# A change to a kernel

A Trainium2 kernel in Tile for eight cores. Each change is traced through the code before it is run; then its result is given, and at the end why.

## The inputs

From the reference program:

~~~python
D_MODEL = 1024
BATCH = 1
SEQ = 1024
DEPTH = 1
N_HEADS = 8
HEAD_DIM = 64
ATTN_WIDTH = N_HEADS * HEAD_DIM
IDX_HEADS = 8
IDX_DIM = 64
TOPK_MAX = 256
Q_BLOCK = 64
POOL_WIDTH = D_MODEL - ATTN_WIDTH
POOL_WINDOWS = (2, 4, 8, 16)
N_POOL_GROUPS = len(POOL_WINDOWS)
POOL_GROUP_DIM = POOL_WIDTH // N_POOL_GROUPS
D_FF = -(-8 * D_MODEL // (3 * 256)) * 256
ROPE_THETA = 10000.0
LN_EPS = 1e-5
ALPHA = (2.0 * DEPTH) ** 0.25
BETA = (8.0 * DEPTH) ** -0.25
N_MOD = 6
IN_SPLITS = (ATTN_WIDTH, ATTN_WIDTH, ATTN_WIDTH, POOL_WIDTH,
             IDX_HEADS * IDX_DIM, IDX_DIM, IDX_HEADS)
W_IN_COLS = sum(IN_SPLITS)
kernel_name = "hymba_dsa_pool_deepnorm_adaln"
_drawn_inputs = setup_float32
def setup_float32(seed: int = 0) -> dict:
    key = jax.random.key(0)
    ks = jax.random.split(key, 16)
    f32 = jnp.float32
    x = jax.random.normal(ks[0], (BATCH, SEQ, D_MODEL), f32)
    c = jax.random.normal(ks[1], (BATCH, D_MODEL), f32)
    w_mod = jax.random.normal(ks[2], (DEPTH, D_MODEL, N_MOD * D_MODEL), f32) * (0.5 * D_MODEL ** -0.5)
    b_mod = 0.02 * jax.random.normal(ks[3], (DEPTH, N_MOD * D_MODEL), f32)
    col_scale = np.concatenate([
        np.full(ATTN_WIDTH, 1.0), np.full(ATTN_WIDTH, 1.0),
        np.full(ATTN_WIDTH, BETA), np.full(POOL_WIDTH, BETA),
        np.full(IDX_HEADS * IDX_DIM, 1.0), np.full(IDX_DIM, 1.0), np.full(IDX_HEADS, 1.0)
    ]).astype(np.float32) * (D_MODEL ** -0.5)
    w_in = jax.random.normal(ks[4], (DEPTH, D_MODEL, W_IN_COLS), f32) * jnp.asarray(col_scale)
    w_pool = jax.random.normal(ks[5], (DEPTH, N_POOL_GROUPS, POOL_GROUP_DIM, POOL_GROUP_DIM), f32) * (POOL_GROUP_DIM ** -0.5)
    pool_scale = 1.0 + 0.1 * jax.random.normal(ks[6], (DEPTH, POOL_WIDTH), f32)
    w_o = jax.random.normal(ks[7], (DEPTH, D_MODEL, D_MODEL), f32) * (BETA * D_MODEL ** -0.5)
    ln1_g = 1.0 + 0.02 * jax.random.normal(ks[8], (DEPTH, D_MODEL), f32)
    ln1_b = 0.02 * jax.random.normal(ks[9], (DEPTH, D_MODEL), f32)
    w_gate = jax.random.normal(ks[10], (DEPTH, D_MODEL, D_FF), f32) * (D_MODEL ** -0.5)
    w_up = jax.random.normal(ks[11], (DEPTH, D_MODEL, D_FF), f32) * (BETA * D_MODEL ** -0.5)
    w_down = jax.random.normal(ks[12], (DEPTH, D_FF, D_MODEL), f32) * (BETA * D_FF ** -0.5)
    ln2_g = 1.0 + 0.02 * jax.random.normal(ks[13], (DEPTH, D_MODEL), f32)
    ln2_b = 0.02 * jax.random.normal(ks[14], (DEPTH, D_MODEL), f32)
    return {"x": x, "c": c, "w_mod": w_mod, "b_mod": b_mod, "w_in": w_in,
            "w_pool": w_pool, "pool_scale": pool_scale, "w_o": w_o,
            "ln1_g": ln1_g, "ln1_b": ln1_b, "w_gate": w_gate, "w_up": w_up,
            "w_down": w_down, "ln2_g": ln2_g, "ln2_b": ln2_b}
def setup_float32(seed=0):
    import zlib
    import numpy as np
    out = dict(_drawn_inputs(seed))
    spreads = {}
    factors = {'b_mod': 8.0,
     'pool_scale': 8.0,
     'ln1_g': 8.841,
     'ln1_b': 8.357,
     'ln2_g': 7.54,
     'ln2_b': 7.87}
    for name, (base, spread) in spreads.items():
        noise = np.random.default_rng([zlib.crc32(name.encode()), seed]).standard_normal(out[name].shape)
        drawn = base * np.exp(spread * noise) if base else spread * noise
        out[name] = __import__('jax').numpy.asarray(drawn.astype(out[name].dtype))
    for name, factor in factors.items():
        out[name] = (out[name] * factor).astype(out[name].dtype)
    return out
def setup_inputs():
    return {k: jnp.asarray(v).astype(jnp.bfloat16) for k, v in setup_float32(0).items()}
~~~

## The kernel

This version passes the check below.

~~~python
import numpy as np
import ml_dtypes
import concourse.bass as bass
from concourse import mybir
from concourse.libnrt import PhysicalAddress, get_dma_mask_from_physical, logical_to_physical_core_id
from concourse.kernels.custom_comms.operand import DstId, remote_transfer
from statistics import NormalDist
from contextlib import ExitStack, contextmanager
BF = mybir.dt.bfloat16
F32 = mybir.dt.float32
I16 = mybir.dt.int16
I32 = mybir.dt.int32
A = mybir.AluOpType
AF = mybir.ActivationFunctionType
AX = mybir.AxisListType
ET = mybir.EngineType
RG = [list(range(8))]
ALPHA = 2.0 ** 0.25
EPS = 1e-5
WINS = (2, 4, 8, 16)
BW = 8192
NIT = 8
def input_shard_spec():
    return {}
def _tables():
    bf = ml_dtypes.bfloat16
    pool = np.zeros((8, 128, 2, 512), np.float32)
    cap = np.zeros((8, 128, 1024), np.float32)
    csT = np.zeros((8, 128, 2, 128), np.float32)
    row = np.zeros((8, 128, 5), np.float32)
    nd = NormalDist()
    inv = 10000.0 ** (-np.arange(0, 64, 2) / 64.0)
    for r in range(8):
        tok = np.array([128 * j + 16 * r + i for j in range(8) for i in range(16)])
        prev = tok - 16
        for g, w in enumerate(WINS):
            for a in range(128):
                t = tok[a]
                cnt = min(t + 1, w)
                d = t - tok
                pool[r, :, 0, g * 128 + a] = ((d >= 0) & (d < w)) / cnt - (d == 0)
                d = t - prev
                pool[r, :, 1, g * 128 + a] = ((d >= 0) & (d < w) & (prev >= 0) & (d <= 16) & (tok // 128 == t // 128)) / cnt
        pool[r, :, 0, :] *= np.tile((tok[:, None] // 128 == tok[None, :] // 128), (1, 4))
        cap[r] = np.where(np.arange(1024)[None, :] <= tok[:, None], 32768.0, -32768.0)
        ang = tok[None, :] * inv[np.arange(128) % 32][:, None]
        csT[r, :, 0, :] = np.cos(ang)
        csT[r, :, 1, :] = np.sin(ang)
        for a, t in enumerate(tok):
            n = t + 1
            row[r, a, 0] = nd.inv_cdf(1 - min(256, 0.995 * n) / n) if n > 256 else 0.0
            row[r, a, 1] = 1.0 if n > 256 else 0.0
            row[r, a, 2] = 0.0 if n > 256 else -32768.0
            row[r, a, 4] = 1.0 / (8000.0 if 256 < n < 266 else 16000.0 if 256 < n < 292 else 32000.0)
            row[r, a, 3] = 0.0 if n > 256 else 2048.0
    rot = np.zeros((128, 128), np.float32)
    for m in range(128):
        b, d = m // 64 * 64, m % 64
        if d < 32:
            rot[b + d + 32, m] = -1.0
        else:
            rot[b + d - 32, m] = 1.0
    ident = np.zeros((128, 2, 128), np.float32)
    ident[:, 0] = np.eye(128)
    ident[:, 1] = rot
    i24 = np.tile(np.arange(1, 25, dtype=np.float32)[None, None], (8, 128, 1))
    return (pool.astype(bf), cap.astype(bf), csT.astype(bf), ident.astype(bf),
            np.concatenate([row, i24], 2).astype(np.float32))
def kernel(tc, ins, outs):
    nc = tc.nc
    t_pool, t_cap, t_cs, t_id, t_row = _tables()
    T_pool = nc.inline_tensor(t_pool, name="t_pool")
    T_cap = nc.inline_tensor(t_cap, name="t_cap")
    T_cs = nc.inline_tensor(t_cs, name="t_cs")
    T_id = nc.inline_tensor(t_id, name="t_id")
    T_row = nc.inline_tensor(t_row, name="t_row")
    x_d = ins["x"][0]
    wmod_d = ins["w_mod"][0].rearrange("(k p) n -> p k n", p=128)
    win_d = ins["w_in"][0].rearrange("(k p) n -> p k n", p=128)
    ld = nc.sync.dma_start
    la = nc.scalar.dma_start
    mm = nc.tensor.matmul
    V, S, G = nc.vector, nc.scalar, nc.gpsimd
    st = ExitStack()
    with st:
        P = st.enter_context(tc.sbuf_pool(name="P", bufs=1))
        ps = st.enter_context(tc.psum_pool(name="ps", bufs=1))
        st.enter_context(tc.manual_schedule(engines={ET.PE, ET.Activation, ET.DVE, ET.Pool, ET.SP}))
        def bank(shape=(128, 512), dt=F32):
            return ps.tile(list(shape), dt, name="mm", tag="mm", bufs=5)
        def w8(name, shape):
            return P.tile(list(shape), BF, name=name, tag="W8", bufs=9)
        def t_(name, shape, dt=BF, **kw):
            return P.tile(list(shape), dt, name=name, **kw)
        cT = t_("cT", [128, 8])
        la(out=cT[:], in_=ins["c"][0].rearrange("(k p) -> p k", p=128))
        ident = t_("ident", [128, 2, 128])
        w_ia = t_("w_ia", [128, 8, 584], tag="wia", bufs=1)
        for k in range(2):
            la(out=w_ia[:, k, :], in_=win_d[:, k, 2048:2632])
        la(out=ident[:], in_=T_id[:, :, :])
        pid = nc.sync.partition_id()
        def wm_tile(n):
            return P.tile([128, 8, 256], BF, name=n, tag="wm", bufs=2)
        brow = t_("brow", [1, 3, 256])
        hb = pid % 2
        goff = pid * 256 + 2048 + (pid // 4) * 2048
        def ld_mod(t, i, off):
            for k in range(0, 8, 2):
                ld(out=t[:, k:k + 2, :], in_=wmod_d[:, k:k + 2, bass.ds(off, 256)])
            ld(out=brow[:, i, :], in_=ins["b_mod"][0:1, bass.ds(off, 256)])
        def ld_win(t, c0, n=512):
            for k in range(8):
                ld(out=t[:, k, :], in_=win_d[:, k, c0:c0 + n])
        wmA = wm_tile("wmA")
        ld_mod(wmA, 0, pid * 256)
        x_own = t_("x_own", [128, 1024])
        xj = x_d.rearrange("(j q) d -> j q d", q=128)
        for k in range(2):
            ld(out=x_own[:, 512 * k:512 * k + 512], in_=xj[:, bass.ds(pid * 16, 16), 512 * k:512 * k + 512])
        cs = t_("cs", [128, 2, 128])
        for k in range(2, 8):
            ld(out=w_ia[:, k, :], in_=win_d[:, k, 2048:2632])
        ld(out=cs[:], in_=T_cs[bass.ds(pid, 1), :, :, :].rearrange("o p a b -> (o p) a b"))
        w_k, w_v, w_q, w_u = [w8(n, (128, 8, 512)) for n in ("w_k", "w_v", "w_q", "w_u")]
        ld_win(w_k, 512)
        rowt = t_("rowt", [128, 29], F32)
        ld(out=rowt[:], in_=T_row[bass.ds(pid, 1), :, :].rearrange("o p a -> (o p) a"))
        cap = t_("cap", [128, 1024], tag="e6", bufs=1)
        wmG = wm_tile("wmG")
        ld_mod(wmG, 1, goff)
        for k in range(2):
            ld(out=cap[:, 512 * k:512 * k + 512], in_=T_cap[bass.ds(pid, 1), :, 512 * k:512 * k + 512].rearrange("o p a -> (o p) a"))
        ld_win(w_q, 0)
        wo = t_("wo", [128, 8, 1024])
        wo_d = ins["w_o"][0].rearrange("(k p) n -> p k n", p=128)
        def ld_wo(ks, by_half):
            for a, b in [(a, b) for a in (range(2) if by_half else ks) for b in (ks if by_half else range(2))]:
                for k, s in (((b, a) if by_half else (a, b)),):
                    ld(out=wo[:, k, 512 * s:512 * s + 512], in_=wo_d[:, k, 512 * s:512 * s + 512])
        x_prev = t_("x_prev", [128, 1024], tag="e2", bufs=1)
        xo = x_d[112:1008, :].rearrange("(j q) d -> j q d", q=128)
        ptab = t_("ptab", [128, 2, 512], tag="e3", bufs=1)
        for k in range(2):
            c = slice(512 * k, 512 * k + 512)
            ld(out=x_prev[0:16, c], in_=x_d[bass.ds(((pid + 7) % 8) * 16, 16), c])
            ld(out=x_prev[16:128, c], in_=xo[:, bass.ds(pid * 16, 16), c])
            ld(out=ptab[:, k, :], in_=T_pool[bass.ds(pid, 1), :, k, :].rearrange("o p b -> (o p) b"))
        ld_win(w_v, 1024)
        wpool = t_("wpool", [128, 4, 128])
        psc = t_("psc", [128, 4])
        gTb = t_("gTb", [128, 2, 8])
        gb = t_("gb", [128, 4, 1024])
        wmB = wm_tile("wmB")
        ld_mod(wmB, 2, pid * 256 + 3072)
        ld(out=psc[:], in_=ins["pool_scale"][0].rearrange("(g d) -> d g", d=128))
        ld_win(w_u, 1536)
        ld(out=wpool[:], in_=ins["w_pool"][0].rearrange("g c d -> c g d"))
        ld_wo((4, 5, 6, 7), True)
        ld_wo((0, 1, 2, 3), False)
        for i, n in enumerate(("ln1_g", "ln1_b")):
            ld(out=gTb[:, i, :], in_=ins[n][0].rearrange("(k p) -> p k", p=128))
        kA = w8("kA", (128, 8, 4, 128))
        hp = w8("hp", (128, 8, 512))
        wgd = ins["w_gate"][0].rearrange("(k p) n -> p k n", p=128)
        wud = ins["w_up"][0].rearrange("(k p) n -> p k n", p=128)
        wdd = ins["w_down"][0].rearrange("(m p) n -> p m n", p=128)
        NT = (4, 4, 3)
        wg, wu, wd = [], [], []
        def ld_ffn():
            for i, n in enumerate(NT):
                wg.append(w8(f"wg{i}", (128, 8, 128 * n)))
                wu.append(w8(f"wu{i}", (128, 8, 128 * n)))
                for t, d in ((wg[i], wgd), (wu[i], wud)):
                    w = 1 if i < 2 else 2
                    for k in range(0, 8, w):
                        ld(out=t[:, k:k + w, :], in_=d[:, k:k + w, bass.ds(hb * 1408 + 512 * i, 128 * n)])
                if i == 0:
                    for e, nm in enumerate(("ln1_g", "ln1_b")):
                        ld(out=gb[:, e, :], in_=ins[nm][0:1, :].broadcast_to([128, 1024]))
            for i, n in enumerate(NT):
                wd.append(w8(f"wd{i}", (128, n, 1024)))
                for m in range(n):
                    ld(out=wd[i][:, m, :], in_=wdd[:, bass.ds(hb * 11 + 4 * i + m, 1), :].rearrange("p o n -> p (o n)"))
            for i, n in enumerate(("ln2_g", "ln2_b")):
                ld(out=gb[:, 2 + i, :], in_=ins[n][0:1, :].broadcast_to([128, 1024]))
        @contextmanager
        def gather(dst, src, pat, **sizes):
            with tc.collective(replica_groups=RG, shared_outs=[dst], sems=1) as cc:
                (rs,) = cc.sems
                n = cc.remote_dma_broadcast_einops(dst, src, remote_sem=rs, repeat=pat, sizes=sizes or None)
                yield
                cc.wait_inc(rs, n, acquire=[dst])
        def allgather(dst, src, pat, **sizes):
            with gather(dst, src, pat, **sizes):
                pass
        konst = t_("konst", [128, 2], F32)
        epst = konst[:, 0:1]
        G.memset(epst, EPS / ALPHA ** 2)
        zw = t_("zw", [128, 512], tag="rl", bufs=4)
        G.memset(zw[:], 0.0)
        hp5 = konst[:, 1:2]
        G.memset(hp5, 0.5)
        good = t_("good", [128, 12])
        gdf = t_("gdf", [128, 12], F32)
        one9 = t_("one9", [128, 1])
        G.memset(one9[:], 1.0)
        one1 = t_("one1", [1, 128])
        G.memset(one1[:], 1.0)
        ridx = t_("ridx", [128, 1024], F32)
        iqZ = t_("iqZ", [128, 8, 128], tag="e1", bufs=1)
        iqB = t_("iqB", [128, 4, 128])
        dgB = t_("dgB", [128, 4, 128])
        for z in (iqZ, iqB, dgB):
            G.memset(z[:], 0.0)
        G.iota(ridx[:], pattern=[[-1, 1024]], base=1024, channel_multiplier=0, allow_small_or_imprecise_dtypes=True)
        pT = P.tile([128, 8, 8, 128], BF, name="pT", tag="big16")
        for j in range(1, 8):
            G.memset(pT[:, j, :, 0:16 * j], 0.0)
        vA = t_("vA", [128, 8, 8, 65])
        vn = t_("vn", [128, 8, 65])
        G.memset(vn[:, :, 64:65], 1.0)
        sc = t_("sc", [128, 3, 8], F32)
        scb = t_("scb", [128, 8])
        S.activation(out=sc[:, 0, :], in_=cT[:], func=AF.Exp, scale=-1.0)
        V.tensor_scalar(out=sc[:, 1, :], in0=sc[:, 0, :], scalar1=1.0, scalar2=None, op0=A.add)
        V.reciprocal(out=sc[:, 2, :], in_=sc[:, 1, :])
        V.tensor_tensor(out=scb[:], in0=sc[:, 2, :], in1=cT[:], op=A.mult)
        scbb = t_("scbb", [128, 8, 128])
        def warm(n):
            pz = bank()
            for _ in range(n):
                mm(pz[:], lhsT=zw[:, 0:128], rhs=zw[:], start=True, stop=True)
        def mod_cols(w, i, dst, ev):
            pm = bank()
            mod_mm(w, i, pm)
            mine = t_(f"mine{i}", [128, 2], F32)
            ev(mine[:], pm[:, 0:2])
            allgather(dst[:], mine[:], "R p f -> S p R f")
        def mod_mm(w, i, pm):
            for c in range(2):
                for k in range(8):
                    mm(pm[:, c:c + 1], lhsT=w[:, k, 128 * c:128 * c + 128], rhs=scb[:, k:k + 1], start=k == 0, stop=False)
                mm(pm[:, c:c + 1], lhsT=brow[:, i, 128 * c:128 * c + 128], rhs=one1[:, 0:1], start=False, stop=True)
        S.copy(scbb[:], scb[:].unsqueeze(2).broadcast_to([128, 8, 128]))
        warm(9)
        modT = t_("modT", [128, 8, 2], F32)
        mod_cols(wmA, 0, modT, V.tensor_copy)
        mT = modT[:].rearrange("p r c -> p (r c)")
        warm(3)
        ptr = [ps.tile([128, 1024], BF, name="ptr", tag="tr"), bank((128, 1024), BF)]
        for a in range(2):
            for k in range(4):
                nc.tensor.transpose(ptr[a][:, 128 * k:128 * k + 128], x_own[:, 512 * a + 128 * k:512 * a + 128 * k + 128], ident[:, 0, :])
        warm(4)
        s1p = t_("s1p", [128, 8], F32)
        V.tensor_scalar(out=s1p[:], in0=mT[:, 8:16], scalar1=1.0, scalar2=None, op0=A.add)
        hT = t_("hT", [128, 8, 128], tag="e5", bufs=1)
        for k in range(4):
            V.tensor_scalar(out=hT[:, k, :], in0=ptr[0][:, 128 * k:128 * k + 128], scalar1=s1p[:, k:k + 1], scalar2=mT[:, k:k + 1], op0=A.mult, op1=A.add)
            S.activation(out=hT[:, 4 + k, :], in_=ptr[1][:, 128 * k:128 * k + 128], func=AF.Identity, scale=s1p[:, 4 + k:5 + k], bias=mT[:, 4 + k:5 + k])
        ikw = t_("ikw", [128, 8, 2, 64], tag="e0", bufs=1)
        for k in range(0, 8, 2):
            V.tensor_copy(ikw[:, k:k + 2, :, :], w_ia[:, k:k + 2, 512:576].unsqueeze(2).broadcast_to([128, 2, 2, 64]))
        def proj(wf, ntile, nm):
            pq = bank()
            for m in range(ntile):
                for k in range(8):
                    mm(pq[:, 128 * m:128 * m + 128], lhsT=wf(k, m), rhs=hT[:, k, :], start=k == 0, stop=k == 7)
            n = 128 * ntile
            raw = t_(nm + "_raw", [128, ntile, 128], tag="raw", bufs=2)
            S.copy(raw[:].rearrange("p m t -> p (m t)"), pq[:, :n])
            return raw
        def rot(raw, ntile):
            pr = bank()
            mm(pr[:, :128 * ntile], lhsT=ident[:, 1, :], rhs=raw[:].rearrange("p m t -> p (m t)"), start=True, stop=True)
            return pr[:, :128 * ntile].rearrange("p (m t) -> p m t", t=128)
        def combine(E, raw, pr, ntile, nm, dst):
            t1 = t_(nm + "_t1", [128, ntile, 128], tag="rt1", bufs=2)
            t2 = t_(nm + "_t2", [128, ntile, 128], tag="rt2", bufs=2)
            E.tensor_tensor(out=t1[:], in0=raw[:], in1=cs[:, 0:1, :].broadcast_to([128, ntile, 128]), op=A.mult)
            E.tensor_tensor(out=t2[:], in0=pr, in1=cs[:, 1:2, :].broadcast_to([128, ntile, 128]), op=A.mult)
            E.tensor_tensor(out=dst[:], in0=t1[:], in1=t2[:], op=A.add)
        cnt = t_("cnt", [128, 9], F32)
        G.memset(cnt[:, 0:1], 2048.0)
        stt = t_("stt", [128, NIT, NIT + 1], F32)
        steps = [BW / 4.0 / 2.0 ** i for i in range(NIT)]
        for i in range(NIT):
            G.memset(stt[:, i, 0:1], -sum(steps[:i + 1]) if i < NIT - 1 else -sum(steps[:i]))
            G.memset(stt[:, :, i + 1], 2.0 * steps[i])
        ikT = t_("ikT", [128, 1, 128])
        ik_raw = proj(lambda k, m: ikw[:, k, :, :].rearrange("p a d -> p (a d)"), 1, "ik")
        pqi2 = [bank((128, 256)) for _ in range(2)]
        def iq_tiles(ms):
            for m in ms:
                for k in range(8):
                    mm(pqi2[m // 2][:, 128 * (m % 2):128 * (m % 2) + 128], lhsT=w_ia[:, k, 128 * m:128 * m + 128], rhs=hT[:, k, :], start=k == 0, stop=k == 7)
        iq_tiles((0,))
        ik_pr = rot(ik_raw, 1)
        combine(V, ik_raw, ik_pr, 1, "ik", ikT)
        ikA = t_("ikA", [128, 8, 128], tag="e7", bufs=1)
        allgather(ikA[:], ikT[:, 0, :], "R p f -> S p R f")
        iq_tiles((1,))
        iq_raw = t_("iq_raw", [128, 4, 128], tag="raw", bufs=2)
        iqv = iqZ[:].rearrange("p (m a) t -> p m a t", a=2)
        def iq_copy(c):
            S.copy(iq_raw[:, 2 * c:2 * c + 2, :].rearrange("p m t -> p (m t)"), pqi2[c][:])
        def iq_finish(c):
            m0 = 2 * c
            pr = bank((128, 256))
            mm(pr[:], lhsT=ident[:, 1, :], rhs=iq_raw[:, m0:m0 + 2, :].rearrange("p m t -> p (m t)"), start=True, stop=True)
            t1 = t_(f"iqt1{c}", [128, 2, 128], tag="rt1", bufs=2)
            t2 = t_(f"iqt2{c}", [128, 2, 128], tag="rt2", bufs=2)
            V.tensor_tensor(out=t1[:], in0=iq_raw[:, m0:m0 + 2, :], in1=cs[:, 0:1, :].broadcast_to([128, 2, 128]), op=A.mult)
            V.tensor_tensor(out=t2[:], in0=pr[:].rearrange("p (m t) -> p m t", t=128), in1=cs[:, 1:2, :].broadcast_to([128, 2, 128]), op=A.mult)
            for a in range(2):
                p = slice(64 * a, 64 * a + 64)
                V.tensor_tensor(out=iqv[p, m0:m0 + 2, a, :], in0=t1[p, :, :], in1=t2[p, :, :], op=A.add)
            for a in range(2):
                p = slice(64 * a, 64 * a + 64)
                S.copy(iqB[p, m0:m0 + 2, 64 * a:64 * a + 64], iqv[p, m0:m0 + 2, a, 64:128])
        pw = bank()
        iw = t_("iw", [128, 8], F32)
        iwL = t_("iwL", [64, 8], F32)
        dg = t_("dg", [128, 8, 128], tag="e4", bufs=1)
        iq_copy(0)
        iq_tiles((2,))
        iq_finish(0)
        iq_tiles((3,))
        iq_copy(1)
        for k in range(8):
            mm(pw[:, 0:8], lhsT=hT[:, k, :], rhs=w_ia[:, k, 576:584], start=k == 0, stop=k == 7)
        for k in range(8):
            mm(pw[0:64, 8:16], lhsT=hT[:, k, 64:128], rhs=w_ia[:, k, 576:584], start=k == 0, stop=k == 7)
        V.tensor_scalar(out=iw[:], in0=pw[:, 0:8], scalar1=1.0 / (8.0 * 8.0 ** 0.5), scalar2=None, op0=A.mult)
        V.tensor_scalar(out=iwL[:], in0=pw[0:64, 8:16], scalar1=1.0 / (8.0 * 8.0 ** 0.5), scalar2=None, op0=A.mult)
        def diag(E, h):
            E.tensor_scalar(out=dg[:, h, :], in0=ident[:, 0, :], scalar1=iw[:, h:h + 1], scalar2=None, op0=A.mult)
        def diagB(E, m):
            E.tensor_scalar(out=dgB[0:64, m, 64:128], in0=ident[0:64, 0, 0:64], scalar1=iwL[:, 2 * m:2 * m + 1], scalar2=None, op0=A.mult)
            E.tensor_scalar(out=dgB[64:128, m, 64:128], in0=ident[64:128, 0, 64:128], scalar1=iw[64:128, 2 * m + 1:2 * m + 2], scalar2=None, op0=A.mult)
        for h in range(3):
            diag(V, h)
        for h in range(3, 8):
            diag(G, h)
        for m in range(4):
            diagB(G, m)
        kT = t_("kT", [128, 4, 128])
        iq_finish(1)
        sc0 = ps.tile([128, 512], F32, name="sc0", tag="big", bufs=2)
        sc1 = ps.tile([128, 512], F32, name="sc1", tag="big", bufs=2)
        ikV = ikA[:].rearrange("p r (j i) -> p j r i", i=16)
        tk = t_("tk", [128, 46], F32)
        c1 = lambda i: tk[:, i:i + 1]
        bst = t_("bst", [128, 8], F32)
        rls = {}
        seq = [(0, h) for h in range(8)] + [(1, m) for m in range(4)]
        def qk(n):
            s, h = seq[n]
            pl = bank()
            mm(pl[:], lhsT=(iqB if s else iqZ)[:, h, :], rhs=ikV[:, 4 * s:4 * s + 4, :, :], start=True, stop=True)
            rl = t_("rl", [128, 512], tag="rl", bufs=4)
            if n % 2 == 0 or n == 11:
                S.activation(out=rl[:], in_=pl[:], func=AF.Relu)
            else:
                V.tensor_scalar(out=rl[:], in0=pl[:], scalar1=0.0, scalar2=None, op0=A.max)
            rls[n] = rl
        def acc(n):
            s, h = seq[n]
            mm((sc1 if s else sc0)[:], lhsT=(dgB if s else dg)[:, h, :], rhs=rls[n][:], start=h == 0, stop=h == (3 if s else 7))
        def gate_rows():
            pg = bank()
            for k in range(8):
                mm(pg[:, 0:256], lhsT=scbb[:, k, :], rhs=wmG[:, k, :], start=k == 0, stop=False)
            mm(pg[:, 0:256], lhsT=one1[:], rhs=brow[:, 1, :], start=False, stop=True)
            S.mul(gm[:], pg[:, 0:256], 1.0 / ALPHA)
        gm = t_("gm", [128, 256])
        gates = t_("gates", [128, 8, 256])
        gv = gates[:].rearrange("p r c -> p (r c)")
        kAr = t_("kAr", [128, 4, 8, 128])
        kV = kA[:].rearrange("p r m (j i) -> p m j r i", i=16)
        qT = t_("qT", [128, 4, 128])
        LAG = 3
        def score_steps(r):
            for n in r:
                qk(n)
                if n >= LAG:
                    acc(n - LAG)
                if n == 2:
                    yield
                if n == 10:
                    V.tensor_reduce(out=c1(0), in_=sc0[:], axis=AX.X, op=A.max, apply_absolute_value=True)
                    V.bn_stats(out=bst[:, 0:6], in_=sc0[:])
                    V.bn_aggr(out=tk[:, 2:4], in_=bst[:, 0:6])
                    V.tensor_scalar(out=c1(0), in0=c1(0), scalar1=1e-30, scalar2=None, op0=A.max)
        for _ in score_steps(range(4)):
            k_raw = proj(lambda k, m: w_k[:, k, 128 * m:128 * m + 128], 4, "k")
        list(score_steps(range(4, 5)))
        k_pr = rot(k_raw, 4)
        k_prs = t_("k_prs", [128, 4, 128], tag="prs", bufs=1)
        S.copy(k_prs[:], k_pr)
        combine(G, k_raw, k_prs[:], 4, "k", kT)
        with gather(kA[:], kT[:], "R p m t -> S p R m t"):
            list(score_steps(range(5, 12)))
            for n in range(12 - LAG, 12):
                acc(n)
            G.tensor_tensor(out=c1(9), in0=c1(3), in1=hp5, op=A.pow)
            q_raw = proj(lambda k, m: w_q[:, k, 128 * m:128 * m + 128], 4, "q")
            gate_rows()
            q_pr = rot(q_raw, 4)
            q_prs = t_("q_prs", [128, 4, 128], tag="prs", bufs=1)
            S.copy(q_prs[:], q_pr)
            V.tensor_reduce(out=c1(1), in_=sc1[:], axis=AX.X, op=A.max, apply_absolute_value=True)
            V.scalar_tensor_tensor(out=c1(5), in0=c1(1), scalar=c1(0), in1=rowt[:, 4:5], op0=A.max, op1=A.mult)
            V.reciprocal(out=c1(6), in_=c1(5))
            u = t_("u", [128, 1024], I16)
            cand = t_("cand", [128, 9], F32)
            gs = t_("gs", [128, 9], F32)
            g16 = t_("g16", [128, 1], I16)
            for a, z in enumerate((sc0, sc1)):
                c = slice(512 * a, 512 * a + 512)
                V.scalar_tensor_tensor(out=u[:, c], in0=z[:], scalar=c1(6), in1=cap[:, c], op0=A.mult, op1=A.min)
            G.tensor_scalar(out=c1(10), in0=c1(9), scalar1=rowt[:, 0:1], scalar2=c1(2), op0=A.mult, op1=A.add)
            G.tensor_scalar(out=c1(11), in0=c1(10), scalar1=c1(6), scalar2=-32000.0 + BW / 2, op0=A.mult, op1=A.max)
            G.tensor_scalar(out=g16[:], in0=c1(11), scalar1=32000.0 - BW / 2, scalar2=None, op0=A.min)
            G.tensor_copy(cand[:, 0:1], g16[:])
            G.tensor_scalar(out=stt[:, :, 0], in0=stt[:, :, 0], scalar1=cand[:, 0:1], scalar2=None, op0=A.add)
            G.tensor_scalar(out=c1(12), in0=cand[:, 0:1], scalar1=-BW / 2, scalar2=rowt[:, 1:2], op0=A.add, op1=A.mult)
            G.tensor_scalar(out=c1(34), in0=c1(12), scalar1=rowt[:, 2:3], scalar2=-1024.0, op0=A.add, op1=A.mult)
            combine(G, q_raw, q_prs[:], 4, "q", qT)
        with gather(gates[:], gm[:], "R p f -> S p R f"):
            ww = t_("ww", [128, 1024], F32, tag="f4", bufs=2)
            S.activation(out=ww[:], in_=u[:], func=AF.Relu, scale=1024.0, bias=c1(34))
            for j in range(8):
                G.tensor_copy(kAr[:, :, j, :].rearrange("p m (r i) -> p m r i", i=16), kV[:, :, j, :, :])
                if j == 2:
                    G.tensor_tensor(out=ww[:], in0=ww[:], in1=ridx[:], op=A.add)
        def expo(j):
            nq = 128 - 16 * j
            for g in range(2):
                pl = bank()
                for hh in range(4):
                    o = 64 * g
                    mm(pl[:, hh * nq:(hh + 1) * nq], lhsT=kAr[o:o + 64, hh, j, :], rhs=qT[o:o + 64, hh, 16 * j:128], start=True, stop=True)
                S.activation(out=pT[:, j, 4 * g:4 * g + 4, 16 * j:128], in_=pl[:, 0:4 * nq].rearrange("p (h t) -> p h t", h=4), func=AF.Exp, scale=0.125)
        def pooled(k):
            pp = bank()
            mm(pp[:], lhsT=x_own[:, 128 * k:128 * k + 128], rhs=ptab[:, 0, :], start=True, stop=False)
            mm(pp[:], lhsT=x_prev[:, 128 * k:128 * k + 128], rhs=ptab[:, 1, :], start=False, stop=True)
            S.activation(out=hp[:, k, :], in_=pp[:], func=AF.Copy, scale=s1p[:, k:k + 1])
        modB = t_("modB", [128, 8, 2], F32)
        mineB = t_("mine2", [128, 2], F32)
        def mod_b():
            pm = bank()
            mod_mm(wmB, 2, pm)
            S.copy(mineB[:], pm[:, 0:2])
        for j in range(8):
            pooled(j)
            if j == 4:
                mod_b()
            if j == 5:
                pv_ = ps.tile([128, 512], F32, name="pv", tag="big", bufs=2)
                for k in range(8):
                    mm(pv_[:], lhsT=hT[:, k, :], rhs=w_v[:, k, :], start=k == 0, stop=k == 7)
        S.copy(vn[:, :, 0:64], pv_[:].rearrange("p (h d) -> p h d", h=8))
        def scale_wo(E, ks):
            for k in ks:
                E.tensor_tensor(out=wo[:, k, :], in0=wo[:, k, :], in1=gv[:, 0:1024], op=A.mult)
        with gather(vA[:].rearrange("p j h d -> p j (h d)"), vn[:].rearrange("p h d -> p (h d)"), "R (j i) c -> S (R i) j c", j=8, i=16):
            pass
        scale_wo(G, (0,))
        with gather(modB[:], mineB[:], "R p f -> S p R f"):
            scale_wo(G, (1,))
        pgc = ps.tile([128, 8, 128], BF, name="pgc", tag="tr")
        for k in range(8):
            nc.tensor.transpose(pgc[:, k, :], gv[:, 128 * k:128 * k + 128], ident[:, 0, :])
        puT = t_("puT", [128, 4, 128], tag="rl", bufs=4)
        pscf = t_("pscf", [128, 4], F32)
        catT = t_("catT", [128, 8, 128], tag="e7", bufs=1)
        mixP = t_("mixP", [128, 8, 128], tag="e5", bufs=1)
        def mix_mm(c, pmx):
            for b in range(4):
                nb_ = 4 * c + b
                for m in (4, 5, 6, 7):
                    mm(pmx[:, 128 * b:128 * b + 128], lhsT=wo[:, m, 128 * nb_:128 * nb_ + 128], rhs=catT[:, m, :], start=m == 4, stop=m == 7)
            return pmx
        def mix_ev(c, pmx):
            for b in range(4):
                nb_ = 4 * c + b
                S.activation(out=mixP[:, nb_, :], in_=pmx[:, 128 * b:128 * b + 128], func=AF.Copy, scale=gcol[:, nb_:nb_ + 1])
        pu = ps.tile([128, 512], F32, name="pu", tag="big", bufs=2)
        def pool_u(gs_):
            for g in gs_:
                for k in range(8):
                    mm(pu[:, 128 * g:128 * g + 128], lhsT=w_u[:, k, 128 * g:128 * g + 128], rhs=hp[:, k, 128 * g:128 * g + 128], start=k == 0, stop=k == 7)
        gcol = t_("gcol", [128, 8], F32)
        expo(0)
        expo(1)
        S.copy(gcol[:], pgc[:, :, 0])
        S.copy(pscf[:], psc[:])
        pool_u((0, 1))
        expo(2)
        pool_u((2, 3))
        S.copy(puT[:].rearrange("p g t -> p (g t)"), pu[:])
        expo(3)
        warm(2)
        po = bank()
        for g in range(4):
            mm(po[:, 128 * g:128 * g + 128], lhsT=wpool[:, g, :], rhs=puT[:, g, :], start=True, stop=True)
        junk = t_("junk", [128, 1024], tag="e1", bufs=1)
        for it in range(NIT):
            V.tensor_scalar(out=junk[:], in0=u[:], scalar1=cand[:, it:it + 1], scalar2=0.0, op0=A.is_ge, op1=A.add, accum_out=cnt[:, it + 1:it + 2])
            V.scalar_tensor_tensor(out=gs[:, 0:it + 2], in0=cnt[:, 0:it + 2], scalar=255.5, in1=stt[:, it, 0:it + 2], op0=A.is_ge, op1=A.mult, accum_out=cand[:, it + 1:it + 2])
        hi = cand[:, NIT:NIT + 1]
        V.scalar_tensor_tensor(out=gs[:, 0:NIT], in0=cnt[:, 1:NIT + 1], scalar=255.5, in1=cnt[:, 1:NIT + 1], op0=A.is_lt, op1=A.mult)
        zc = t_("zc", [128, 1024], F32, tag="f4", bufs=2)
        V.scalar_tensor_tensor(out=zc[:], in0=u[:], scalar=hi, in1=ww[:], op0=A.is_lt, op1=A.mult)
        V.tensor_reduce(out=c1(14), in_=gs[:, 0:NIT], axis=AX.X, op=A.max)
        cd = t_("cd", [128, 32], F32, tag="rt1", bufs=2)
        top = t_("top", [128, 24], F32, tag="rt2", bufs=2)
        zq = zc[:].rearrange("p (k f) -> p f k", f=4)
        for f in range(4):
            V.max(out=cd[:, 8 * f:8 * f + 8], in_=zq[:, f, :])
            if f == 0:
                V.tensor_scalar(out=c1(15), in0=c1(14), scalar1=-1.0, scalar2=256.0, op0=A.mult, op1=A.add)
        for f in range(3):
            V.max(out=top[:, 8 * f:8 * f + 8], in_=cd[:])
            if f == 0:
                V.tensor_reduce(out=c1(35), in_=cd[:].rearrange("p (f k) -> p f k", k=8)[:, :, 7], axis=AX.X, op=A.max)
            if f < 2:
                V.match_replace(out=cd[:], in_to_replace=top[:, 8 * f:8 * f + 8], in_values=cd[:], imm_value=0.0)
        V.scalar_tensor_tensor(out=cd[:, 0:24], in0=rowt[:, 5:29], scalar=c1(15), in1=top[:], op0=A.is_equal, op1=A.mult, accum_out=c1(32))
        V.scalar_tensor_tensor(out=c1(33), in0=c1(32), scalar=rowt[:, 1:2], in1=rowt[:, 3:4], op0=A.mult, op1=A.add)
        sel = t_("sel", [128, 1024], tag="e0", bufs=1)
        for a in range(2):
            V.tensor_scalar(out=sel[:, 512 * a:512 * a + 512], in0=ww[:, 512 * a:512 * a + 512], scalar1=c1(33), scalar2=None, op0=A.is_ge)
        V.tensor_tensor(out=catT[:, 4:8, :], in0=po[:].rearrange("p (g t) -> p g t", t=128), in1=pscf[:].unsqueeze(2).broadcast_to([128, 4, 128]), op=A.mult)
        ld_ffn()
        pm_ = [ps.tile([128, 512], BF, name="pm_", tag="tr"), bank((128, 512), BF)]
        for a in range(2):
            for j in range(4 * a, 4 * a + 4):
                nc.tensor.transpose(pm_[a][:, 128 * (j % 4):128 * (j % 4) + 128], sel[:, 128 * j:128 * j + 128], ident[:, 0, :])
        mT_ = t_("mT_", [128, 8, 128], tag="e4", bufs=1)
        V.tensor_copy(mT_[:, 0:4, :].rearrange("p j t -> p (j t)"), pm_[0][:])
        expo(4)
        S.copy(mT_[:, 4:8, :].rearrange("p j t -> p (j t)"), pm_[1][:])
        expo(5)
        mix0 = mix_mm(0, ps.tile([128, 512], F32, name="mix0", tag="big", bufs=2))
        expo(6)
        expo(7)
        mix_ev(0, mix0)
        for j in range(8):
            nq = 128 - 16 * j
            V.tensor_tensor(out=pT[:, j, :, 16 * j:128], in0=pT[:, j, :, 16 * j:128], in1=mT_[:, j:j + 1, 16 * j:128].broadcast_to([128, 8, nq]), op=A.mult)
            if j == 0:
                pa = [bank((128, 4, 65)) for _ in range(2)]
            for h in range(8):
                mm(pa[h // 4][:, h % 4, :], lhsT=pT[:, j, 4 * (h % 2) + h // 2, :], rhs=vA[:, j, h, :], start=j == 0 and h % 4 == 0, stop=j == 7 and h % 4 == 3)
            if j == 1:
                mix_ev(1, mix_mm(1, bank()))
        scale_wo(V, (2, 3))
        V.scalar_tensor_tensor(out=c1(36), in0=c1(35), scalar=rowt[:, 1:2], in1=c1(33), op0=A.mult, op1=A.is_le)
        V.scalar_tensor_tensor(out=good[:, 8:9], in0=c1(33), scalar=1025.0, in1=c1(36), op0=A.is_ge, op1=A.mult)
        z1 = [ps.tile([128, 512], F32, name=f"z1{a}", tag="big", bufs=2) for a in range(2)]
        def z1_rest(ss=range(2)):
            for s in ss:
                mm(z1[s][:], lhsT=ident[:, 0, :], rhs=x_own[:, 512 * s:512 * s + 512], start=True, stop=False)
                for b in range(4):
                    mm(z1[s][:, 128 * b:128 * b + 128], lhsT=mixP[:, 4 * s + b, :], rhs=ident[:, 0, :], start=False, stop=False)
        z1_rest((0,))
        rs = t_("rs", [128, 8], F32)
        at = t_("at", [128, 8, 64], tag="rl", bufs=4)
        atf = at[:].rearrange("p h d -> p (h d)")
        pc = [ps.tile([128, 256], BF, name="pc", tag="tr"), bank((128, 256), BF)]
        for g in range(2):
            V.reciprocal(out=rs[:, 4 * g:4 * g + 4], in_=pa[g][:, :, 64])
        for g in range(2):
            V.tensor_tensor(out=at[:, 4 * g:4 * g + 4, :], in0=pa[g][:, :, 0:64], in1=rs[:, 4 * g:4 * g + 4].unsqueeze(2).broadcast_to([128, 4, 64]), op=A.mult)
            for m in (2 * g, 2 * g + 1):
                nc.tensor.transpose(pc[g][:, 128 * (m % 2):128 * (m % 2) + 128], atf[:, 128 * m:128 * m + 128], ident[:, 0, :])
            (V.tensor_copy if g else S.copy)(catT[:, 2 * g:2 * g + 2, :].rearrange("p m t -> p (m t)"), pc[g][:])
        z1_rest((1,))
        G.tensor_scalar(out=gdf[:, 0:8], in0=rs[:], scalar1=1e-30, scalar2=1e25, op0=A.max, op1=A.min)
        G.tensor_tensor(out=gdf[:, 0:8], in0=gdf[:, 0:8], in1=rs[:], op=A.subtract)
        G.tensor_scalar(out=good[:, 0:8], in0=gdf[:, 0:8], scalar1=0.0, scalar2=None, op0=A.is_equal)
        mB = modB[:].rearrange("p r c -> p (r c)")
        gT = t_("gT", [128, 2, 8], F32)
        g2p = t_("g2p", [128, 8], F32)
        b2p = t_("b2p", [128, 8], F32)
        sp2 = t_("sp2", [128, 8], F32)
        G.tensor_copy(gT[:], gTb[:])
        G.tensor_scalar(out=sp2[:], in0=mB[:, 8:16], scalar1=1.0, scalar2=None, op0=A.add)
        G.tensor_tensor(out=g2p[:], in0=gT[:, 0, :], in1=sp2[:], op=A.mult)
        G.tensor_tensor(out=b2p[:], in0=gT[:, 1, :], in1=sp2[:], op=A.mult)
        G.tensor_tensor(out=b2p[:], in0=b2p[:], in1=mB[:, 0:8], op=A.add)
        def project(ms):
            for s in range(2):
                for m in ms:
                    mm(z1[s][:], lhsT=catT[:, m, :], rhs=wo[:, m, 512 * s:512 * s + 512], start=False, stop=m == 3)
        pf = bank()
        mm(pf[0:1, 0:9], lhsT=one9[:], rhs=good[:, 0:9], start=True, stop=True)
        project((0, 1, 2, 3))
        fl = t_("fl", [1, 2], F32)
        fli = t_("fli", [1, 1], I32)
        V.tensor_reduce(out=fl[:, 0:1], in_=pf[0:1, 0:9], axis=AX.X, op=A.add)
        V.tensor_scalar(out=fli[:], in0=fl[:, 0:1], scalar1=128.0 * 9 - 0.5, scalar2=None, op0=A.is_lt)
        class Stats:
            def __init__(self, z, nm):
                self.z = z
                self.bs = t_(nm + "bs", [128, len(z), 6], F32)
                self.mv = t_(nm + "mv", [128, 4], F32)
                self.mu, self.rstd = self.mv[:, 0:1], self.mv[:, 3:4]
            def moments(self):
                for s, t in enumerate(self.z):
                    V.bn_stats(out=self.bs[:, s, :], in_=t)
                V.bn_aggr(out=self.mv[:, 0:2], in_=self.bs[:])
            def root(self):
                S.activation(out=self.mv[:, 2:3], in_=self.mv[:, 1:2], func=AF.Sqrt, bias=epst)
                V.reciprocal(out=self.rstd, in_=self.mv[:, 2:3])
        l1 = Stats([z[:] for z in z1], "l1")
        bad = nc.values_load(fli[0:1, 0:1], min_val=0, max_val=1, engines=[ET.PE, ET.Activation, ET.DVE])
        l1.moments()
        warm(3)
        with tc.If(bad > 0):
            lo, cd, ct, nd = c1(40), c1(41), c1(42), c1(43)
            def bisect(src, need, bits):
                for b in bits:
                    V.tensor_scalar(out=cd, in0=lo, scalar1=2.0 ** b, scalar2=None, op0=A.add)
                    V.tensor_scalar(out=junk[:], in0=src, scalar1=cd, scalar2=0.0, op0=A.is_ge, op1=A.add, accum_out=ct)
                    V.tensor_scalar(out=ct, in0=ct, scalar1=need, scalar2=2.0 ** b, op0=A.is_ge, op1=A.mult)
                    V.tensor_tensor(out=lo, in0=lo, in1=ct, op=A.add)
            V.memset(lo, -32768.0)
            bisect(u[:], 256.0, range(15, -1, -1))
            V.tensor_scalar(out=junk[:], in0=u[:], scalar1=lo, scalar2=0.0, op0=A.is_gt, op1=A.add, accum_out=ct)
            V.tensor_scalar(out=nd, in0=ct, scalar1=-1.0, scalar2=256.0, op0=A.mult, op1=A.add)
            V.tensor_scalar(out=sel[:], in0=u[:], scalar1=lo, scalar2=None, op0=A.is_gt)
            V.scalar_tensor_tensor(out=zc[:], in0=u[:], scalar=lo, in1=ridx[:], op0=A.is_equal, op1=A.mult)
            V.memset(lo, 0.0)
            bisect(zc[:], nd, range(10, -1, -1))
            V.scalar_tensor_tensor(out=sel[:], in0=zc[:], scalar=lo, in1=sel[:], op0=A.is_ge, op1=A.add)
            V.scalar_tensor_tensor(out=sel[:], in0=cap[:], scalar=0.0, in1=sel[:], op0=A.is_gt, op1=A.mult)
            V.tensor_scalar(out=ww[:], in0=sel[:], scalar1=1.0, scalar2=1.0e30, op0=A.subtract, op1=A.mult)
            for h in range(8):
                o = 64 * (h % 2)
                for a in range(2):
                    pl = bank()
                    mm(pl[:], lhsT=qT[o:o + 64, h // 2, :], rhs=kAr[o:o + 64, h // 2, 4 * a:4 * a + 4, :].rearrange("p j t -> p (j t)"), start=True, stop=True)
                    V.tensor_tensor(out=zc[:, 512 * a:512 * a + 512], in0=pl[:], in1=ww[:, 512 * a:512 * a + 512], op=A.add)
                V.tensor_reduce(out=c1(44), in_=zc[:], axis=AX.X, op=A.max)
                V.tensor_scalar(out=c1(45), in0=c1(44), scalar1=-0.125, scalar2=None, op0=A.mult)
                S.activation(out=junk[:], in_=zc[:], func=AF.Exp, scale=0.125, bias=c1(45))
                pj = ps.tile([128, 1024], BF, name="pj", tag="tr")
                for j in range(8):
                    nc.tensor.transpose(pj[:, 128 * j:128 * j + 128], junk[:, 128 * j:128 * j + 128], ident[:, 0, :])
                S.copy(mT_[:].rearrange("p j t -> p (j t)"), pj[:])
                ph = bank((128, 65))
                for j in range(8):
                    mm(ph[:], lhsT=mT_[:, j, :], rhs=vA[:, j, h, :], start=j == 0, stop=j == 7)
                V.reciprocal(out=rs[:, h:h + 1], in_=ph[:, 64:65])
                V.tensor_scalar(out=at[:, h, :], in0=ph[:, 0:64], scalar1=rs[:, h:h + 1], scalar2=None, op0=A.mult)
            pj = ps.tile([128, 1024], BF, name="pj", tag="tr")
            for m in range(4):
                nc.tensor.transpose(pj[:, 128 * m:128 * m + 128], atf[:, 128 * m:128 * m + 128], ident[:, 0, :])
            S.copy(catT[:, 0:4, :].rearrange("p m t -> p (m t)"), pj[:, 0:512])
            z1_rest()
            project((0, 1, 2, 3))
            l1.moments()
        warm(3)
        S.activation(out=pscf[:, 0:1], in_=hp5, func=AF.Sqrt)
        l1.root()
        mu, rstd = l1.mu, l1.rstd
        nb = t_("nb", [128, 1], F32)
        V.scalar_tensor_tensor(out=nb[:], in0=mu, scalar=-1.0, in1=rstd, op0=A.mult, op1=A.mult)
        n1 = [t_(f"n1_{q}", [128, 256]) for q in range(4)]
        h2T = t_("h2T", [128, 8, 128], tag="e3", bufs=1)
        for q in range(2):
            c = slice(256 * q, 256 * q + 256)
            S.activation(out=n1[2 + q][:], in_=z1[1][:, c], func=AF.Identity, bias=nb[:], scale=rstd)
            V.tensor_scalar(out=n1[q][:], in0=z1[0][:, c], scalar1=mu, scalar2=rstd, op0=A.subtract, op1=A.mult)
        pn = [ps.tile([128, 256], BF, name="pn", tag="tr")] + [bank((128, 256), BF) for _ in range(3)]
        p7 = bank((128, 128), BF)
        for q in (0, 2, 1, 3):
            for e in range(2):
                nc.tensor.transpose(p7[:] if (q, e) == (3, 1) else pn[q][:, 128 * e:128 * e + 128], n1[q][:, 128 * e:128 * e + 128], ident[:, 0, :])
        for k in (0, 4, 1, 5, 2, 6, 3, 7):
            src = p7[:] if k == 7 else pn[k // 2][:, 128 * (k % 2):128 * (k % 2) + 128]
            if 3 < k < 7:
                S.activation(out=h2T[:, k, :], in_=src, func=AF.Identity, scale=g2p[:, k:k + 1], bias=b2p[:, k:k + 1])
            else:
                V.tensor_scalar(out=h2T[:, k, :], in0=src, scalar1=g2p[:, k:k + 1], scalar2=b2p[:, k:k + 1], op0=A.mult, op1=A.add)
        S.activation(out=pscf[:, 0:1], in_=hp5, func=AF.Silu)
        h2P = t_("h2P", [128, 8, 128], tag="e5", bufs=1)
        part_t = t_("part", [128, 2, 512], tag="e1", bufs=1)
        part = [part_t[:, a, :] for a in range(2)]
        al = P.tile([128, 4, 8, 256], BF, name="al", tag="big16")
        r1f = t_("r1f", [128, 1024], F32, tag="f4", bufs=2)
        r1 = t_("r1", [128, 1024], tag="e6", bufs=1)
        def route(arm, q):
            me = arm.logical
            base = me - me % 8
            src = arm.pa.phys
            dst = logical_to_physical_core_id(base + q, arm.node_id_4, trn_type="TRN2")
            m = get_dma_mask_from_physical(src, dst) if src != dst else 0xffff
            l = [e for e in range(16) if m >> e & 1][:8]
            assert len(l) == 8
            p = PhysicalAddress.from_phys(dst)
            return DstId(rid=p.rid, pnc=p.pnc), sum(1 << e for e in l)
        with tc.collective(replica_groups=RG, shared_outs=[h2P[:], part_t[:], al[:]], sems=8) as cc:
            hand = cc.remote_sem_update_broadcast(cc.sems[7]).ins
            def to_peer(src, dst, sem):
                for arm in tc.SwitchCoreId([ET.Pool]):
                    d, mask = route(arm, (arm.logical % 8) ^ 1)
                    cc.remote_dma_fused([remote_transfer(dst_ids=[d], dma_engine_mask=mask, remote_sem=sem.sem, src=src, dst=dst)])
            to_peer(h2T[:], h2P[:], cc.sems[0])
            hids = t_("hids", [128, 2, 11, 128], tag="wia", bufs=1)
            def gate_up(who, i):
                h2 = (h2T, h2P)[who]
                hid = hids[:, who, :, :]
                n = NT[i]
                pgt = bank()
                put = bank()
                if who == 0 and i == 0:
                    for k in (0, 4, 1, 5, 2, 6, 3, 7):
                        for m in range(n):
                            mm(pgt[:, 128 * m:128 * m + 128], lhsT=wg[i][:, k, 128 * m:128 * m + 128], rhs=h2[:, k, :], start=k == 0 and m == 0, stop=k == 7 and m == n - 1)
                else:
                    for m in range(n):
                        for k in range(8):
                            mm(pgt[:, 128 * m:128 * m + 128], lhsT=wg[i][:, k, 128 * m:128 * m + 128], rhs=h2[:, k, :], start=k == 0, stop=k == 7)
                for m in range(n):
                    for k in range(8):
                        mm(put[:, 128 * m:128 * m + 128], lhsT=wu[i][:, k, 128 * m:128 * m + 128], rhs=h2[:, k, :], start=k == 0, stop=k == 7)
                sg = t_("sg", [128, 512], tag="raw", bufs=2)
                S.activation(out=sg[:, 0:128 * n], in_=pgt[:, 0:128 * n], func=AF.Silu)
                V.tensor_tensor(out=hid[:, 4 * i:4 * i + n, :].rearrange("p m t -> p (m t)"), in0=put[:, 0:128 * n], in1=sg[:, 0:128 * n], op=A.mult)
                if who == 0 and i == 0:
                    for s in range(2):
                        c = slice(512 * s, 512 * s + 512)
                        V.scalar_tensor_tensor(out=r1f[:, c], in0=z1[s][:], scalar=mu, in1=gb[:, 0, c], op0=A.subtract, op1=A.mult)
                        V.scalar_tensor_tensor(out=r1f[:, c], in0=r1f[:, c], scalar=rstd, in1=gb[:, 1, c], op0=A.mult, op1=A.add)
                for d in {(0, 1): (0,), (1, 1): (1,), (1, 2): (2,)}.get((who, i), ()):
                    V.tensor_tensor(out=wd[d][:], in0=wd[d][:], in1=gv[:, 1024:2048].unsqueeze(1).broadcast_to([128, NT[d], 1024]), op=A.mult)
            for who, i in ((0, 0), (1, 0), (0, 1), (1, 1), (1, 2), (0, 2)):
                if (who, i) == (1, 0):
                    cc.wait_inc(cc.sems[0], 8, acquire=[h2P[:]])
                gate_up(who, i)
            S.activation(out=pscf[:, 0:1], in_=hp5, func=AF.Sqrt)
            hid0, hid1 = hids[:, 0, :, :], hids[:, 1, :, :]
            for s in range(2):
                pp = bank()
                for m in range(11):
                    mm(pp[:], lhsT=hid1[:, m, :], rhs=wd[m // 4][:, m % 4, 512 * s:512 * s + 512], start=m == 0, stop=m == 10)
                mypart = t_(f"mypart{s}", [128, 512], tag="rl", bufs=4)
                S.copy(mypart[:], pp[:])
                to_peer(mypart[:], part[s], cc.sems[1 if s == 0 else 6])
            z2 = [ps.tile([128, 512], F32, name=f"z2{a}", tag="big", bufs=2) for a in range(2)]
            z2[1] = z2[1][:, 0:256]
            z2 = [z2[0][:], z2[1], bank((128, 256))[:]]
            zq2 = [z2[0][:, 0:256], z2[0][:, 256:512], z2[1], z2[2]]
            for s in range(2):
                cc.wait_inc(cc.sems[1 if s == 0 else 6], 8, acquire=[part[s]])
                c = slice(512 * s, 512 * s + 512)
                V.tensor_tensor(out=r1[:, c], in0=r1f[:, c], in1=part[s], op=A.add)
            for z, o in zip(z2, (0, 512, 768)):
                c = slice(o, o + z.shape[1])
                for m in range(11):
                    mm(z, lhsT=hid0[:, m, :], rhs=wd[m // 4][:, m % 4, c], start=m == 0, stop=False)
                mm(z, lhsT=ident[:, 0, :], rhs=r1[:, c], start=False, stop=True)
            l2 = Stats(z2, "l2")
            l2.moments()
            l2.root()
            mu2, rstd2 = l2.mu, l2.rstd
            y1 = t_("ytmp", [128, 1024], F32, tag="f4", bufs=2)
            y = [t_(f"y{q}", [128, 256], tag="rl", bufs=4) for q in range(4)]
            for q in range(4):
                c = slice(256 * q, 256 * q + 256)
                V.scalar_tensor_tensor(out=y1[:, c], in0=zq2[q], scalar=mu2, in1=gb[:, 2, c], op0=A.subtract, op1=A.mult)
                V.scalar_tensor_tensor(out=y[q][:], in0=y1[:, c], scalar=rstd2, in1=gb[:, 3, c], op0=A.mult, op1=A.add)
            od = outs[0][0].rearrange("(j p) d -> p j d", p=128)
            oj = outs[0][0].rearrange("(j p) d -> j p d", p=128)
            for arm in tc.SwitchCoreId([ET.Pool, ET.SP]):
                d, mask = route(arm, 0)
                rr = 16 * (arm.logical % 8)
                def arrived(q):
                    cc.wait_inc(cc.sems[2 + q], 56, acquire=[al[:, q, :, :]])
                    ld(out=od[16:128, :, 256 * q:256 * q + 256], in_=al[16:128, q, :, :])
                for q in range(4):
                    if rr == 0:
                        ld(out=oj[:, 0:16, 256 * q:256 * q + 256], in_=y[q][:])
                        if q > 0:
                            arrived(q - 1)
                    else:
                        cc.remote_dma_fused([remote_transfer(dst_ids=[d], dma_engine_mask=1 << e, remote_sem=cc.sems[2 + q].sem, src=y[q][16 * j:16 * j + 16, :], dst=al[rr:rr + 16, q, j, :])
                                             for j, e in enumerate(x for x in range(16) if mask >> x & 1)])
                if rr == 0:
                    arrived(3)
            cc.wait_inc(cc.sems[7], hand.remote_sem_inc(), acquire=[al[:]])
~~~

## The check

Each version is built for the chip and then run in the instruction-level simulator with its race detector on. The run must end, and the outputs must be finite and agree with the reference within bounds. A version can fail by a data race, a semaphore race, a deadlock, NaN or inf, wrong values, a read of memory that it has not written, or a refusal by the build. The simulator fills memory that was never written with NaN and refuses most reads of bytes that still belong to an earlier tile. Tile gives a tile its slot at its first write; tiles of one tag take their slots in the order in which the code first writes them, while other ready work may be reordered; a deadlock over slots is found when the kernel is built.

## Change 1, to the kernel above

~~~diff
--- before.py
+++ after.py
@@ -471,6 +471,8 @@
         scale_wo(G, (0,))
         with gather(modB[:], mineB[:], "R p f -> S p R f"):
             scale_wo(G, (1,))
+        V.scalar_tensor_tensor(out=c1(36), in0=c1(35), scalar=rowt[:, 1:2], in1=c1(33), op0=A.mult, op1=A.is_le)
+        V.scalar_tensor_tensor(out=good[:, 8:9], in0=c1(33), scalar=1025.0, in1=c1(36), op0=A.is_ge, op1=A.mult)
         pgc = ps.tile([128, 8, 128], BF, name="pgc", tag="tr")
         for k in range(8):
             nc.tensor.transpose(pgc[:, k, :], gv[:, 128 * k:128 * k + 128], ident[:, 0, :])
@@ -558,9 +560,7 @@
                 mm(pa[h // 4][:, h % 4, :], lhsT=pT[:, j, 4 * (h % 2) + h // 2, :], rhs=vA[:, j, h, :], start=j == 0 and h % 4 == 0, stop=j == 7 and h % 4 == 3)
             if j == 1:
                 mix_ev(1, mix_mm(1, bank()))
-        scale_wo(V, (2, 3))
-        V.scalar_tensor_tensor(out=c1(36), in0=c1(35), scalar=rowt[:, 1:2], in1=c1(33), op0=A.mult, op1=A.is_le)
-        V.scalar_tensor_tensor(out=good[:, 8:9], in0=c1(33), scalar=1025.0, in1=c1(36), op0=A.is_ge, op1=A.mult)
+        scale_wo(V, (2,))
         z1 = [ps.tile([128, 512], F32, name=f"z1{a}", tag="big", bufs=2) for a in range(2)]
         def z1_rest(ss=range(2)):
             for s in ss:
@@ -579,6 +579,7 @@
             for m in (2 * g, 2 * g + 1):
                 nc.tensor.transpose(pc[g][:, 128 * (m % 2):128 * (m % 2) + 128], atf[:, 128 * m:128 * m + 128], ident[:, 0, :])
             (V.tensor_copy if g else S.copy)(catT[:, 2 * g:2 * g + 2, :].rearrange("p m t -> p (m t)"), pc[g][:])
+        scale_wo(V, (3,))
         z1_rest((1,))
         G.tensor_scalar(out=gdf[:, 0:8], in0=rs[:], scalar1=1e-30, scalar2=1e25, op0=A.max, op1=A.min)
         G.tensor_tensor(out=gdf[:, 0:8], in0=gdf[:, 0:8], in1=rs[:], op=A.subtract)
~~~

### Trace

1. The hunks, in order.
 - Hunk 1 inserts two `V.scalar_tensor_tensor` after the modB gather. They read `c1(35)`, `c1(33)` and `rowt[:, 1:2]`, and write `c1(36)` (tile `tk`, column 36) and `good[:, 8:9]`.
 - Hunk 2 removes the same two instructions from after the attention loop, and narrows `scale_wo(V, (2, 3))` to `(2,)`.
 - Hunk 3 adds `scale_wo(V, (3,))` after the `at`/`pc` loop, before `z1_rest((1,))`. It touches `wo[:, 3, :]` and `gv[:, 0:1024]`.
 - No pool tag, bank, semaphore or shape changes.

2. Who writes `c1(33)` and `c1(35)` before the new place?
 - `tk` is declared as `tk = t_("tk", [128, 46], F32)`, with no memset over it.
 - The writers of column 35: `V.tensor_reduce(out=c1(35), in_=cd[:]...)`, inside `for f in range(3)` at f == 0. That loop comes after the NIT bisection, which comes after `expo(3)` and `warm(2)`, all later than the gather of modB.
 - The writers of column 33: `V.scalar_tensor_tensor(out=c1(33), in0=c1(32), ...)`, later still.
 - Columns written before the insertion are 0, 1, 2, 3, 5, 6, 9, 10, 11, 12 and 34. Neither 33 nor 35 is among them. `c1` is a plain slice of one tile, so no other name covers those bytes; `tk[:, 2:4]` covers columns 2 and 3 only.

3. Could scheduling carry the two instructions past the later writers? The context is `tc.manual_schedule(engines={ET.PE, ET.Activation, ET.DVE, ET.Pool, ET.SP})`, which lists DVE. Dependencies follow traced order: a read traced before a write becomes a write-after-read, so the later writes wait for the read. The read therefore sees the bytes as they were before the writes, on every schedule.

4. What do those bytes hold? `tk` is a tile in pool P with its own name as tag, bufs=1, so no earlier tile of the tag filled it, and its slot is already taken by the write of `c1(0)`. Columns 33 and 35 were never written; the simulator fills such memory with NaN. The first new instruction reads `c1(35)` as in0 and `c1(33)` as in1. This is a read of memory that was never written.

5. Would the fault surface as G, or as wrong values further on? Suppose the read itself were tolerated.
 - `A.mult` of NaN by `rowt[:, 1:2]`, then `is_le` against NaN, gives a comparison result, probably 0; the second gives `NaN >= 1025` times that, also 0.
 - `good[:, 8:9]` would then be 0, a finite value, so the sum in `pf[0:1, 0:9]` would fall from 1152 to 1024, below `128.0 * 9 - 0.5`, and `fli` becomes 1.
 - `bad > 0` then takes the exact fallback branch, which rebuilds `sel`, `at`, `catT` and z1. The output could remain within bounds by that road, since the branch is an exact recomputation.
 - The check, however, names a read of memory not written as a failure of its own, and NaN operands on the way are met at the first new instruction. The read comes before any of these consequences.

6. Does the fallback branch itself suffer from the move? It reads neither `c1(36)` nor `c1(35)`; it writes `c1(40)` to `c1(45)` before reading them. Nothing more there.

7. Hunk 3: is `wo[:, 3, :]` scaled before its reader?
 - `project((0, 1, 2, 3))` reads `wo[:, m, ...]` for m = 3 and is traced after `z1_rest((1,))`, hence after the new `scale_wo(V, (3,))`.
 - `mix_mm` reads only m in (4, 5, 6, 7), so it never touches slice 3.
 - `gv` is `gates`, written by the gather whose `wait_inc` acquires it far earlier. Slices 0 and 1 stay on G, slice 2 on V, slice 3 on V exactly once. The product is unchanged.
 - The neighbours on DVE are `V.tensor_copy` into `catT` and, next, the `fl` reduce; no operand is shared with them. Both inputs start at partition 0. This place closes on the `project` line.

8. Is `good[:, 8:9]` in time for its reader? The matmul `mm(pf[0:1, 0:9], lhsT=one9[:], rhs=good[:, 0:9], ...)` comes later, so order holds, but the value was computed from step 2's unwritten columns. Operand legality is unchanged: all SBUF, partition 0, fp32 in and bf16 out for `good`.

9. Weighing. Only one fault is found, and it is certain on every schedule: the moved threshold test reads `c1(35)` and `c1(33)` before the `V.tensor_reduce` and `V.scalar_tensor_tensor` that first write them. Hunk 3 is harmless. The forecast is that the run stops on a read of never-written memory at the first inserted instruction; NaN on the way is the runner-up name for the same fault, and a pass through the fallback branch is the remote alternative.

Verdict before the run: it reads memory that it has not written, or goes out of bounds (chance of passing: 4 in 100).

### Result

The version read memory that it had not written, or went out of bounds.

~~~text
concourse.bass_interp.WorkerFailure: Worker process crashed during simulation: 1 (exit code 1), 2 (exit code 1), 3 (exit code 1), 4 (exit code 1), 5 (exit code 1), 6 (exit code 1), 7 (exit code 1), 8 (exit code 1)
Worker 1 raised RuntimeError: Attempt to read data for sbuf tensor tk_468 (id: 67) accessed memory that's uninitialized
(The other workers' errors are in this exception's `raised`, and on stderr.)
~~~

## Trying a fix

Steps 2 and 4 of the trace found this fault. The message's `tk_468` is the tile `tk`: the first inserted `V.scalar_tensor_tensor` reads `c1(35)` and `c1(33)` of it before their only writers. A repair has to place the pair after the write of `c1(33)`, and before `mm(pf[0:1, 0:9], ...)`.

~~~diff
--- before.py
+++ after.py
@@ -472,6 +472,4 @@
         with gather(modB[:], mineB[:], "R p f -> S p R f"):
             scale_wo(G, (1,))
-        V.scalar_tensor_tensor(out=c1(36), in0=c1(35), scalar=rowt[:, 1:2], in1=c1(33), op0=A.mult, op1=A.is_le)
-        V.scalar_tensor_tensor(out=good[:, 8:9], in0=c1(33), scalar=1025.0, in1=c1(36), op0=A.is_ge, op1=A.mult)
         pgc = ps.tile([128, 8, 128], BF, name="pgc", tag="tr")
         for k in range(8):
@@ -537,4 +535,6 @@
         for a in range(2):
             V.tensor_scalar(out=sel[:, 512 * a:512 * a + 512], in0=ww[:, 512 * a:512 * a + 512], scalar1=c1(33), scalar2=None, op0=A.is_ge)
+        V.scalar_tensor_tensor(out=c1(36), in0=c1(35), scalar=rowt[:, 1:2], in1=c1(33), op0=A.mult, op1=A.is_le)
+        V.scalar_tensor_tensor(out=good[:, 8:9], in0=c1(33), scalar=1025.0, in1=c1(36), op0=A.is_ge, op1=A.mult)
         V.tensor_tensor(out=catT[:, 4:8, :], in0=po[:].rearrange("p (g t) -> p g t", t=128), in1=pscf[:].unsqueeze(2).broadcast_to([128, 4, 128]), op=A.mult)
         ld_ffn()
~~~

Placed after the `sel` loop, the pair finds columns 33 and 35 written, and `good[:, 8:9]` is ready long before the `pf` matmul. It still stands earlier than in the original kernel, and the split of `scale_wo` stays. No tile, bank or count is added. The remaining risk is a second fault in the moved `scale_wo(V, (3,))`, but it precedes `project` and scales slice 3 once, so a pass is very likely. Chance of passing: 96 in 100.

The patched version passed the check.

The run confirms that the pair, placed after both writers, ends the unwritten read; the patched version was not run on a chip. The patch cures the fault and adds no wait beyond the data's own. It gives up only the place beside the modB gather: the pair still stands ahead of the attention loop, and the `scale_wo` split stays. No run tested that split alone. The code shows no other place to mend.

## Why change 1 failed

The rule comes from the check's own terms and the message: a read of unwritten SBUF by a DVE instruction such as this `V.scalar_tensor_tensor` stops the run. A read traced before a write cannot be satisfied by it, since the write waits for the read. In the first kernel the pair followed the attention loop, so both writers were traced before it.

By the code, a chip would compute `good[:, 8:9]` from leftover bytes. That column of the guard would mean nothing, though columns 0 to 7 would still test `rs`: the kernel could skip a needed fallback or take a needless one. Whether these inputs' output changes is not run.

The trace in hindsight. Step 2 decided it by listing the columns of `tk` written before the insertion, and a recount gives the same list. Step 4 named the failure that the message reports.

The total of 1152 falling to 1024 in step 5 holds if the comparison gives 0 and columns 0 to 7 hold ones, since a column of ones sums to 128. That NaN compares to 0 was a guess ("probably 0"), and the run stopped before it mattered.

The move of `scale_wo(V, (3,))`, closed in step 7, stays in the patched version, which passed. That bears it out for the simulator only.

To carry over. When a check on computed statistics is moved earlier, find the first write of each scratch column it reads, not merely of the tile; columns of one scratch tile are filled at different points of the program.
